# A change to a kernel

A Trainium2 kernel in raw Bass. Each change is traced through the code before it is run; then its result is given, and at the end why.

## The inputs

From the reference program:

~~~python
D_MODEL = 1024
BATCH = 1
SEQ = 256
DEPTH = 2
N_MIXERS = 2
RET_QK_DIM = 256
RET_HEADS = D_MODEL // RET_QK_DIM
RET_V_DIM = 2 * RET_QK_DIM
RET_QK = RET_HEADS * RET_QK_DIM
RET_V = RET_HEADS * RET_V_DIM
RET_CHUNK = 128
ROPE_BASE = 10000.0
DILATED_PAIRS = ((128, 1), (512, 4), (2048, 16))
ATT_GROUPS = 3
ATT_HEAD_DIM = 64
ATT_HEADS = D_MODEL // ATT_HEAD_DIM
ATT_GROUP_W = ATT_HEADS * ATT_HEAD_DIM
BAND_BLOCK = 128
NUM_BUCKETS = 32
MAX_DISTANCE = 2048
D_FF = ((8 * D_MODEL + 3 * 256 - 1) // (3 * 256)) * 256
DEEPNORM_ALPHA = (2 * DEPTH) ** 0.25
DEEPNORM_BETA = (8 * DEPTH) ** -0.25
LN_EPS = 1e-5
GN_EPS = 1e-5
GRID_W = 64
CTX_LEN = 256
N_EVEN = (DEPTH + 1) // 2
N_ODD = DEPTH // 2
C_HYENA = D_MODEL // 2
C_NA = D_MODEL - C_HYENA
NA_HEAD_DIM = 32
NA_HEADS = C_NA // NA_HEAD_DIM
NA_WIN_R = 8
NA_WIN_C = 16
NA_QB = 16
NA_BAND = NA_QB + NA_WIN_C
HYENA_ORDER = 2
HYENA_SHORT = 3
HYENA_EMB = 33
HYENA_BANDS = (HYENA_EMB - 1) // 2
HYENA_FILTER_HID = 64
def setup_inputs(seed=0):
    out = dict(first_inputs(seed))
    for name, value in second_inputs(seed + 1).items():
        if name != "x":
            out[name + "_2"] = value
    return out
def setup_inputs(seed=0):
    import zlib
    import numpy as np
    out = dict(_drawn_inputs(seed))
    spreads = {}
    factors = {'rel_bias': 2.976,
     'hy_f_b1_2': 2.698,
     'hy_f_b2_2': 2.713,
     'hy_f_freq_2': 8.0,
     'na_rpb_2': 2.863,
     'b_router_2': 2.837,
     'final_g_2': 8.535,
     'hy_short_b_2': 2.808}
    for name, (base, spread) in spreads.items():
        noise = np.random.default_rng([zlib.crc32(name.encode()), seed]).standard_normal(out[name].shape)
        drawn = base * np.exp(spread * noise) if base else spread * noise
        out[name] = __import__('jax').numpy.asarray(drawn.astype(out[name].dtype))
    for name, factor in factors.items():
        out[name] = (out[name] * factor).astype(out[name].dtype)
    return out
~~~

## The kernel

This version passes the check below. Parts that the changes do not touch are left out, as marked.

~~~python
from contextlib import ExitStack
import numpy as np
import concourse.bass as bass
from concourse import mybir
F32 = mybir.dt.float32
ALU = mybir.AluOpType
ACT = mybir.ActivationFunctionType
AX_X = mybir.AxisListType.X
P = 128
T = 256
TT = T // P
D = 1024
KD = D // P
RING = 3
RING_E = 6
SPLIT = 4
HALF = 1024
AHEAD = 2
# ... lines 19 to 44 left out
FIRST_BLOCK = {}
_n = 0
for _name, _count in STREAM:
    FIRST_BLOCK[_name] = _n
# ... lines 49 to 51 left out
SLOT_OF, LANDING = [], []
# ... lines 53 to 75 left out
HERE = At()
class Signal:
    def __init__(self, sem, stages, credits=0):
        self.sem = sem
# ... lines 80 to 83 left out
            total += count
    def after(self, stage, k=0):
        return self.base[stage] + k + 1
ACT_STAGE = {"m1": 0, "m3": 1}
# ... lines 88 to 101 stand in the diff
    first = 9 * (h // 4 + 1) + (0, 3, 5, 7)[h % 4]
    return tuple(range(first, first + (3, 2, 2, 2)[h % 4]))
def build(nc, a, out):
    ctx = ExitStack()
    with ctx:
# ... lines 107 to 110 left out
        FR = mybir.dt.float32r
        raw3 = sb("raw3", [P, RING, SLOT])
        w_hi = sb("w_hi", [P, SPLIT, HALF], FR)
        w_lo = sb("w_lo", [P, SPLIT, HALF], FR)
        x_hi = sb("x_hi", [P, KD, T], FR)
# ... lines 116 to 150 left out
        ps = ctx.enter_context(nc.psum_tensor("ps", [P, 8, BANK], F32))
# ... lines 152 to 201 left out
        y_dft = carve(4096, 4, 2, P)
        z_eo = carve(5120, 2, 2, T)
# ... lines 204 to 207 left out
        z_sd = work[:, :, 512:1024].rearrange("p t (f c) -> p t f c", f=2)
# ... lines 209 to 215 left out
        z_u = carve(9216, TT, T)
# ... lines 217 to 271 left out
        def raw(s):
            return raw3[:, s, :] if s < RING else m_raw[:, s - RING, :]
# ... lines 274 to 280 left out
        hi_ready = sem("hi_ready")
        split_ready = sem("split_ready")
        split_free = sem("split_free")
# ... lines 284 to 297 left out
        fm_hi = Signal(sem("fm_hi"), CUT)
# ... lines 299 to 314 left out
        PROJ = [("ret_in", 24), ("att_in", 36), ("w_in", 16), ("four_a", 8), ("four_y", 4)]
        proj_saved = Signal(sem("proj_saved"), PROJ, credits=6)
# ... lines 317 to 367 left out
        tok_saved = sem("tok_saved")
# ... lines 369 to 371 left out
        conv_f, conv_y, conv_t, conv_out = sem("conv_f"), sem("conv_y"), sem("conv_t"), sem("conv_out")
        conv_kept, waves_mixed, sides_mixed, filters_mixed = (sem("conv_kept"), sem("waves_mixed"), sem("sides_mixed"),
# ... lines 374 to 377 left out
        def used(stage, n):
            return SPLIT + 2 * (FIRST_BLOCK[stage] + n) + 2
# ... lines 380 to 383 left out
        def _(sp):
            rows = a["stream"].rearrange("n p w -> p n w")
            def load(stage, n, at=HERE, item=None):
                b = FIRST_BLOCK[stage] + n
                if b < RING:
                    pass
                elif b < FIRST_BLOCK["moe"]:
                    sp.wait_ge(split_ready, at.plus(2 * (b - RING) + 2, 12))
                elif n < RING_E and at.e is None:
                    sp.wait_ge(split_ready, 2 * (b - n))
                    if n == 0:
                        sp.wait_ge(x_ready.sem, x_ready.after("m2", 1))
                else:
                    sp.wait_ge(split_ready, at.plus(2 * (b - RING_E) + 2, 12, 84))
                first = at.plus(b, 6) if item is None else item * MOE_BLOCKS + at.plus(b, 6)
                src = rows[:, b, :] if at.i is None and item is None else rows[:, bass.ds(first, 1), :]
                dst = raw(SLOT_OF[b])
                if at.i is not None or item is not None:
                    dst = dst.rearrange("p (k w) -> p k w", k=1)
                sp.dma_start(dst, src).then_inc(landed[SLOT_OF[b]], 16)
# ... lines 404 to 424 left out
            for b in range(6):
                load("w_in", b)
            def nat_stack(h):
                if h <= 2:
                    sp.wait_ge(proj_saved.sem, proj_saved.after("w_in", 5))
# ... lines 430 to 432 left out
                for i, (k, q) in enumerate(((n_k_hi, n_q_hi), (n_k_hi, n_q_lo), (n_k_lo, n_q_hi))):
                    rows = slice(i * NHD, (i + 1) * NHD)
# ... lines 435 to 438 left out
            for b in range(5):
                if b == 3:
                    nat_stack(1)
                    nat_stack(2)
                load("w_in", 6 + b)
            for h in range(3, NH):
# ... lines 445 to 452 stand in the diff
            load_glu("moe", 7, False, HERE, 0)
            sp.wait_ge(table_ready, 1)
            count = sp.value_load(table[0:1, ITEMS - 1:ITEMS], min_val=EXPERTS, max_val=ITEMS - 1)
# ... lines 456 to 458 left out
            for b in range(AHEAD):
                sp.wait_ge(split_ready, count * 84 + (2 * (FIRST_BLOCK["moe"] + b - RING_E) + 2))
                sp.dma_start(raw(b), rows[:, FIRST_BLOCK["moe"] + b, :]).then_inc(landed[b], 16)
            sp.wait_ge(x_ready.sem, x_ready.after("fin", 0))
            sp.dma_start(out[0:P, :], work[:, 0, :]).then_inc(out_done, 16)
            for half in range(2):
                c = slice(half * BANK, half * BANK + BANK)
# ... lines 466 to 469 left out
        def _(pool):
# ... lines 471 to 532 left out
            pool.dma_start(y_dft, a["dft"]).then_inc(aux["hyena_in"], 16)
# ... lines 534 to 558 left out
                nc.gpsimd.tensor_tensor(rows, rows, n_mask.unsqueeze(1).broadcast_to([P, 6, GRID_W]), ALU.add
                                        ).then_inc(bias_masked, 1)
            def mix_filters(o):
                pool.wait_ge(hy_act, 14 + 4 * o)
# ... lines 563 to 580 stand in the diff
                    nat_bias(h + 1)
# ... lines 582 to 591 stand in the diff
            load_modulation(2, 0, ADA_SLOTS)
            load_gate(1, (x_summed.sem, x_summed.after("mix", 1)))
            load_modulation(2, ADA_SLOTS)
            load_modulation(3)
# ... lines 596 to 601 left out
        def _(pe):
            mm = nc.tensor.matmul
            def half_block(stage, n, half, at=HERE):
                m = 2 * (FIRST_BLOCK[stage] + n) + half
                pe.wait_ge(split_ready, at.plus(m + 1, 12, 84))
                return w_hi[:, m % SPLIT, :], w_lo[:, m % SPLIT, :]
            def cut_block(stage, n, at=HERE):
                return [[v.rearrange("p (k w) -> p k w", k=4) for v in half_block(stage, n, h, at)] for h in range(2)]
            def mm3(dst, lhs, rhs, start, stop):
                mm(dst, lhs[0], rhs[0], start=start, stop=False)
                mm(dst, lhs[0], rhs[1], start=False, stop=False)
                return mm(dst, lhs[1], rhs[0], start=False, stop=stop)
            def x_tile(k, t):
                return x_hi[:, k, t * P:(t + 1) * P], x_lo[:, k, t * P:(t + 1) * P]
            def x_all(k):
                return x_hi[:, k, :], x_lo[:, k, :]
            def column_tile(w, k, cols):
                return w[k // 4][0][:, k % 4, cols], w[k // 4][1][:, k % 4, cols]
# ... lines 620 to 645 left out
            def project_wide(stage, n, g, tiles, shift=0, after_quarter=None, banks=None, after_half=None, after_third=None,
                             tile_summed=None):
                base = PROJ_BASE[stage]
                for t in range(len(tiles)):
                    if banks is None:
                        pe.wait_ge(proj_saved.sem, base + g + t + 1)
                    else:
                        pe.wait_ge(proj_saved.sem, proj_saved.after(stage, RET_PRIOR[g - 8] + t))
                for q in range(4):
# ... lines 655 to 662 left out
                    last.then_inc(split_free, 1)
# ... lines 664 to 669 left out
            def accumulate(stage, n, lhs, k0, start, stop, at=HERE, tiles=TT):
                for k in range(2):
# ... lines 672 to 677 left out
                    last.then_inc(split_free, 1)
            def accumulate_last(stage, n, lhs, k0, start=False):
# ... lines 680 to 689 left out
                last.then_inc(split_free, 2)
            def wait_acc(stage):
                pe.wait_ge(acc_read.sem, acc_read.base[stage])
            def glu(stage, units, odd, tiles, lhs, at=HERE, per_item=0, after_first=None, in_second=None,
# ... lines 694 to 696 left out
                def columns(n, q0, bank, at):
                    for q in (q0, q0 + 1):
# ... lines 699 to 704 left out
                        last.then_inc(split_free, 1)
                def first_columns(n, b):
                    w = []
                    for t in range(tiles):
# ... lines 709 to 715 left out
                        for half in range(2):
# ... lines 717 to 724 left out
                            if t:
                                last.then_inc(split_free, 1)
# ... lines 727 to 775 left out
                if odd:
# ... lines 777 to 783 left out
                    last.then_inc(split_free, 2)
# ... lines 785 to 789 left out
                    last.then_inc(split_free, 2)
# ... lines 791 to 815 left out
            for b in range(8):
                w = cut_block("ret_in", b)
                g = PROJ_BASE["ret_in"] + b
                pe.wait_ge(proj_saved.sem, g + 1)
# ... lines 820 to 825 left out
                last.then_inc(split_free, 2)
# ... lines 827 to 837 left out
            def ret_values(h):
                pe.wait_ge(st_saved, h + 1)
                pe.wait_ge(proj_saved.sem, proj_saved.after("ret_in", 8 + 2 * h + 1))
# ... lines 841 to 893 left out
            def att_block(n):
                part, bank = n % 9 // 3, 6 + n % 2
                w = cut_block("att_in", n)
                if n >= 2:
                    pe.wait_ge(proj_saved.sem, proj_saved.after("att_in", n - 2))
# ... lines 899 to 908 left out
                last.then_inc(split_free, 2)
            def att_scores(h):
                quad, f = h // 4, h % 4 // 2
                pe.wait_ge(proj_saved.sem, proj_saved.after("att_in", 9 * quad + 5))
# ... lines 913 to 935 left out
            def att_mix(h):
                quad = h // 4
                if h % 4 == 0:
                    pe.wait_ge(proj_saved.sem, proj_saved.after("att_in", 9 * quad + 8))
# ... lines 940 to 952 left out
            def quad_turn(quad):
                pe.wait_ge(att_scaled, 2 * quad + 2)
                if quad == 0:
                    pe.wait_ge(proj_saved.sem, proj_saved.after("att_in", 34))
                elif quad == 1:
                    pe.wait_ge(proj_saved.sem, proj_saved.after("att_in", 35))
# ... lines 959 to 966 left out
            def quad_out(b, t, between=None):
# ... lines 968 to 970 left out
                for k in range(2):
# ... lines 972 to 975 left out
                    if t:
                        last.then_inc(split_free, 1)
# ... lines 978 to 1044 left out
            def filter_spectrum(i):
                o, part, f = i // 4, i % 4 // 2, i % 2
                src = y_h[:, f, 2 * o + 1, :] if part else y_sum[:, o, f, :]
                mm(ps[:, SPECTRUM_BANK[i], :], y_dft[:, part, f, :], src, start=True, stop=True).then_inc(hy_pe, 1)
# ... lines 1049 to 1068 left out
            def columns_256(n, bank):
                w = cut_block("w_in", n)
                for f in range(2):
                    for k in range(KD):
                        if n == 0 and f == 0 and k % 2 == 0:
                            pe.wait_ge(fm_saved.sem, fm_saved.after("m0", k // 2))
                        last = mm3(ps[:, bank, f * T:(f + 1) * T], column_tile(w, k, slice(f * P, (f + 1) * P)), x_all(k),
                                   k == 0, k == KD - 1)
                last.then_inc(split_free, 2)
            pe.wait_ge(hy_act, 14)
            pe.wait_ge(proj_saved.sem, g0 + 1)
# ... lines 1080 to 1087 left out
            pe.wait_ge(proj_saved.sem, g0 + 2)
            columns_256(1, in_bank(1))
            pe.wait_ge(fm_saved.sem, fm_saved.after("mc", 3))
            pe.wait_ge(hy_act, 18)
            for n in range(2):
                w = cut_block("w_in", 2 + n)
                for f in range(2):
                    g = 2 + 2 * n + f
                    pe.wait_ge(proj_saved.sem, g0 + g + 1)
                    wf = [column_tile(w, k, slice(f * P, (f + 1) * P)) for k in range(KD)]
                    for k in range(KD):
                        mm3(ps[:, in_bank(g), 0:T], wf[k], x_all(k), k == 0, k == KD - 1)
                    for k in range(KD):
                        last = mm3(ps[:, in_bank(g), T:2 * T], wf[k], (h_hi[:, k, :], h_lo[:, k, :]),
                                   k == 0, k == KD - 1)
# ... lines 1103 to 1127 stand in the diff
                                                   z[:, 2 * half + c, t:T:2], ident)
# ... lines 1129 to 1148 stand in the diff
                            last = mm(ps[:, BACK_BANK[s], c * T + t * P:c * T + (t + 1) * P],
                                      z_sd[:, part, t, c * P:(c + 1) * P], y_dft[:, 2 + part, t, :],
                                      start=part == 0, stop=part == 1)
                last.then_inc(conv_t, 1)
            def nat_scores(h, it):
                if h:
                    pe.wait_ge(negmax.sem, negmax.after("nat", 2 * (h - 1) + it))
                if h == 0:
                    q = [v[0:NHD, 0, it * P:(it + 1) * P] for v in (n_q_hi, n_q_lo)]
                    k = [v[0:NHD, 0, :] for v in (n_k_hi, n_k_lo)]
                    mm3(ps[:, it, :], q, k, True, True).then_inc(scored.sem, 1)
# ... lines 1160 to 1191 left out
            def first_scores():
                pe.wait_ge(proj_saved.sem, proj_saved.after("w_in", 5))
# ... lines 1194 to 1198 left out
            project_wide("w_in", 4, 6, tok_tiles + ctx_tiles, shift=2, after_quarter=first_scores, after_third=first_turn,
                         tile_summed=values_summed)
            for h in range(NH):
                if h:
                    nat_turn(h, 0)
                    nat_turn(h, 1)
# ... lines 1205 to 1219 stand in the diff
                    conv_turn(TOKEN_HEAD.index(h))
            pe.wait_ge(fm_saved.sem, fm_saved.after("hy", 3))
            wait_acc("mix_out")
            accumulate("mix_out", 0, x_tile, 0, True, False)
            accumulate("mix_out", 1, x_tile, 2, False, False)
            pe.wait_ge(fm_saved.sem, fm_saved.after("nat", 0))
            accumulate("mix_out", 2, x_tile, 4, False, False)
            pe.wait_ge(fm_saved.sem, fm_saved.after("nat", 1))
            accumulate_last("mix_out", 3, x_tile, 6)
# ... lines 1229 to 1235 left out
            for g in range(4):
                pe.wait_ge(modulated.sem, modulated.after("m2", g))
                for t in range(TT):
                    i = 2 * g + t
                    if i >= 4:
                        pe.wait_ge(proj_saved.sem, proj_saved.after("four_a", i - 4))
# ... lines 1242 to 1245 left out
            for d in range(KD):
                q = d // 2
                if d % 2 == 0:
                    pe.wait_ge(proj_saved.sem, proj_saved.after("four_a", 4 + q))
# ... lines 1250 to 1259 left out
            for b in range(3):
                pe.wait_ge(proj_saved.sem, proj_saved.after("four_y", b))
                accumulate("fourier", b, x_tile, 2 * b, b == 0, False)
            pe.wait_ge(proj_saved.sem, proj_saved.after("four_y", 3))
# ... lines 1264 to 1372 left out
        def _(act):
# ... lines 1374 to 1378 left out
            def ahead(stage, n, at=HERE, halves=(0, 1)):
                b = FIRST_BLOCK[stage] + n + AHEAD
                act.wait_ge(landed[SLOT_OF[b]],
                            at.plus(LANDING[b], 32 if b < FIRST_BLOCK["moe"] else 16, 112))
                for h in halves:
                    m = 2 * (b) + h
                    act.wait_ge(split_free, at.plus(m + 1, 12, 84))
                    nc.scalar.activation(w_hi[:, m % SPLIT, :], raw(SLOT_OF[b])[:, h * HALF:(h + 1) * HALF], ACT.Copy
                                         ).then_inc(hi_ready, 1)
# ... lines 1388 to 1457 left out
            def glu(stage, units, odd, tiles, at=HERE, per_item=0, after_turn=None, in_second=None,
# ... lines 1459 to 1463 left out
                def high(u, at, width=4):
                    act.wait_ge(h_turned.sem, at.plus(h_turned.after(stage, u), 1, per_item))
                    src = psf[:, 6 * BANK:6 * BANK + width * tiles * P].rearrange("p (f t) -> p f t", f=width)
                    nc.scalar.activation(h_hi[:, 0:width, 0:tiles * P], src, ACT.Copy).then_inc(h_high.sem, 1)
                def silu(u, n, at, width=512):
                    act.wait_ge(split_free, at.plus(used(stage, n), 12, 84))
# ... lines 1470 to 1516 left out
            for b in range(8):
                ahead("ret_in", b)
                act.wait_ge(split_free, used("ret_in", b))
                nc.scalar.activation(r_raw[:, b, :, :].rearrange("p f t -> p (f t)"), ps[:, 2 + (g0 + b) % 6, :],
                                     ACT.Copy).then_inc(proj_saved.sem, 1)
# ... lines 1522 to 1525 left out
            for nb in range(8):
# ... lines 1527 to 1532 left out
                act.wait_ge(split_free, used("ret_in", 8 + 2 * nb + 1))
                for t in range(TT):
                    dst = (r_v if nb < 4 else r_gate)[:, t, (nb % 4) * BANK:(nb % 4 + 1) * BANK]
                    nc.scalar.activation(dst, ps[:, 4 + 2 * (nb % 2) + t, :], ACT.Copy if nb < 4 else ACT.Silu
                                         ).then_inc(proj_saved.sem, 1)
# ... lines 1538 to 1554 left out
            def att_high(n):
# ... lines 1556 to 1558 left out
                act.wait_ge(split_free, used("att_in", n))
# ... lines 1560 to 1655 left out
            def spectrum_kept(i):
# ... lines 1657 to 1659 left out
                nc.scalar.activation(dst, ps[:, SPECTRUM_BANK[i], :], ACT.Copy).then_inc(hy_act, 1)
# ... lines 1661 to 1684 left out
            for n in range(2):
                ahead("w_in", n)
                act.wait_ge(split_free, used("w_in", n))
# ... lines 1688 to 1694 left out
            for n in range(2):
                ahead("w_in", 2 + n)
                act.wait_ge(split_free, used("w_in", 2 + n))
                for f in range(2):
                    nc.scalar.activation(n_k_hi[:, 2 * n + f, :], in_bank(2 + 2 * n + f), ACT.Copy).then_inc(in_hi, 1)
            def z_middle(i):
                act.wait_ge(split_free, used("w_in", 6 + i))
                for f in range(2):
                    c = 2 * i + f
                    ins = nc.scalar.activation(z[:, c, :], ps[:, Z_BANK[i], f * T:(f + 1) * T], ACT.Identity,
                                               bias=col("short_b", c), scale=col("short_w", 3 * c + 1))
                ins.then_inc(in_hi, 1)
            def conv_tokens(s):
# ... lines 1708 to 1710 left out
                nc.scalar.activation(z_u[:, :, :].rearrange("p t c -> p (t c)"), ps[:, TOKEN_BANK[s], :], ACT.Copy
                                     ).then_inc(tok_saved, 1)
            def conv_keep(s):
                act.wait_ge(conv_f, s + 1)
                if s:
# ... lines 1716 to 1725 stand in the diff
                act.wait_ge(negmax.sem, negmax.after("nat", 2 * h + it))
                p = n_p[:, it, :]
                nc.scalar.activation(p, p, ACT.Exp, bias=a_stat[:, it, h:h + 1], scale=-1.0,
                                     accum_out=a_stat[:, 2 + it, h:h + 1]).then_inc(probs.sem, 1)
            def nat_probs(h, it):
# ... lines 1731 to 1734 left out
                nc.scalar.activation(n_pt_hi[:, it * BANK:(it + 1) * BANK], ps[:, 2 + it, :], ACT.Copy
                                     ).then_inc(probs_hi.sem, 1)
            def nat_parts(h):
                act.wait_ge(mixed.sem, mixed.after("nat", h))
                g, r = h // 4, h % 4 * NHD
                nc.scalar.activation(n_y[r:r + NHD, g // 2, g % 2 * T:(g % 2 + 1) * T], ps[0:NHD, 4, 0:T], ACT.Copy)
                if g and h % 4 == 0:
                    act.wait_ge(head_saved.sem, head_saved.after("nat", g - 1))
                nc.scalar.activation(n_y_low[r:r + NHD, :], ps[NHD:2 * NHD, 4, 0:T], ACT.Copy).then_inc(nat_part, 1)
# ... lines 1744 to 1749 left out
            for t in range(4):
                if t < 3:
                    act.wait_ge(values_summed, t + 1)
                else:
                    act.wait_ge(split_free, used("w_in", 5))
                nc.scalar.activation(n_v[:, t, :, 0, :], in_bank(6 + t).rearrange("p (h c) -> p h c", h=NH), ACT.Copy
                                     ).then_inc(in_hi, 1)
            ahead("w_in", 5, halves=(1,))
            for h in range(NH):
# ... lines 1759 to 1764 left out
                if h - 1 in Z_HEAD:
                    ahead("w_in", 6 + Z_HEAD.index(h - 1))
                if h in Z_HEAD:
                    z_middle(Z_HEAD.index(h))
                if h in FORWARD_HEAD:
# ... lines 1770 to 1777 stand in the diff
                nc.scalar.activation(reversed_rows(x_hi[:, 4 + 2 * pair:6 + 2 * pair, :]),
                                     n_y[:, pair, :].rearrange("p (a i) -> p a i", i=P), ACT.Copy
                                     ).then_inc(fm_hi.sem, 1)
            for b in range(3):
                ahead("mix_out", b)
# ... lines 1783 to 1791 left out
            ahead("mix_out", 3)
# ... lines 1793 to 1796 left out
            nc.scalar.activation(mod[:, 2, 16:24, 0], ps[:, 5, 32:48].rearrange("p (f c) -> p f c", c=2)[:, :, 0], ACT.Copy
                                 ).then_inc(gate_kept, 1)
            ahead("ffn2", 32)
            for q in range(8):
# ... lines 1801 to 1804 left out
                nc.scalar.activation(dst[:, 1, :, ::-1], src[:, :, 1:HALF_WAVES], ACT.Copy).then_inc(proj_saved.sem, 1)
# ... lines 1806 to 1810 left out
            nc.scalar.activation(router_cols[:, :, 0:EXPERTS], router_w[:, :, :], ACT.Copy).then_inc(router_cut, 1)
# ... lines 1812 to 1830 left out
            def item_high(nth):
                act.wait_ge(m_g_saved, 2 * nth)
                nc.scalar.activation(x_hi[:, :, 0:P], m_g[:, 1, :, :], ACT.Copy).then_inc(m_x_high, 1)
# ... lines 1834 to 1843 left out
            def weighted_high(nth):
                for half in range(2):
                    act.wait_ge(yc_weighted, nth * 2 + half + 1)
                    nc.scalar.activation(m_yc_hi[:, halves[half]], m_yc[:, halves[half]], ACT.Copy).then_inc(yc_high, 1)
            with act.Fori(0, count) as e:
                at = At(None, e)
                def next_high():
                    act.wait_ge(split_free, at.plus(used("moe", 37), 0, 84))
# ... lines 1852 to 1869 left out
        def _(dve):
# ... lines 1871 to 1876 left out
            V.memset(stat[:, 5:6], 0.0).then_inc(split_free, SPLIT)
            V.memset(stat[:, 6:7], 0.0).then_inc(silu_done.sem, 1)
            V.memset(stat[:, 7:8], 0.0).then_inc(h_cut.sem, 1)
            V.memset(stat[:, 2:3], 0.0).then_inc(proj_saved.sem, 6)
            V.memset(stat[:, 4:5], 0.0).then_inc(acc_read.sem, 4)
            def ahead(stage, n, at=HERE, halves=(0, 1)):
                b = FIRST_BLOCK[stage] + n + AHEAD
                for h in halves:
                    m = 2 * (b) + h
                    dve.wait_ge(hi_ready, at.plus(m + 1, 12, 84))
                    V.tensor_tensor(w_lo[:, m % SPLIT, :], raw(SLOT_OF[b])[:, h * HALF:(h + 1) * HALF],
                                    w_hi[:, m % SPLIT, :].bitcast(F32), ALU.subtract).then_inc(split_ready, 1)
# ... lines 1889 to 1918 left out
            def layer_norm(stage, xs, n, acc, alpha=ALPHA, by_tile=False, beside=None):
# ... lines 1920 to 1941 left out
                if by_tile:
                    def centred(t):
                        dve.wait_ge(roots.sem, roots.after(f"ln{n}", t))
                        link(V.reciprocal(stat[:, 22 + t:23 + t], stat[:, 20 + t:21 + t]))
                        V.tensor_scalar(work[:, t, :], work[:, t, :], stat[:, 12 + 2 * t:13 + 2 * t],
                                        stat[:, 22 + t:23 + t], ALU.subtract, ALU.mult).then_inc(x_ready.sem, 1)
                    centred(0)
                    dve.wait_ge(split_free, acc)
# ... lines 1950 to 1961 left out
                dve.wait_ge(split_free, acc)
# ... lines 1963 to 2017 left out
            def residual(stage, xs, acc):
                for t in range(TT):
                    if t == 0:
                        dve.wait_ge(tile_summed.sem, tile_summed.after(stage))
                    else:
                        dve.wait_ge(split_free, acc)
# ... lines 2024 to 2035 left out
            def mixer_residual():
                def weighted(t):
# ... lines 2038 to 2041 left out
                    dve.wait_ge(acc_read.sem, acc_read.after("mix_out", 2 * t + 1))
# ... lines 2043 to 2053 left out
                dve.wait_ge(tile_summed.sem, tile_summed.after("mix_out"))
# ... lines 2055 to 2231 left out
            for b in range(8):
                ahead("ret_in", b)
                dve.wait_ge(proj_saved.sem, proj_saved.after("ret_in", b))
# ... lines 2235 to 2249 left out
            def group_norm(h):
# ... lines 2251 to 2257 left out
                for t in range(TT):
# ... lines 2259 to 2261 left out
                    V.tensor_scalar(r_y[:, t, h * RDV:(h + 1) * RDV], ps[:, 1 + u % 3, :], stat[:, 12 + 2 * t:13 + 2 * t],
                                    stat[:, 22 + t:23 + t], ALU.subtract, ALU.mult).then_inc(y_read, 1)
            def gated(h):
                for t in range(TT):
                    y = r_y[:, t, h * RDV:(h + 1) * RDV]
                    dve.wait_ge(proj_saved.sem, proj_saved.after("ret_in", 16 + 2 * h + t))
# ... lines 2268 to 2295 left out
            def att_low(n):
# ... lines 2297 to 2314 left out
                ins.then_inc(proj_saved.sem, 1)
# ... lines 2316 to 2351 left out
            def quad_low(quad):
                dve.wait_ge(fm_hi.sem, fm_hi.after("att", quad))
                c = slice(2 * quad, 2 * quad + 2)
                V.tensor_tensor(reversed_rows(x_lo[:, c, :]), as_rows(a_y[:, c, :]),
                                reversed_rows(x_hi[:, c, :]).bitcast(F32), ALU.subtract).then_inc(fm_saved.sem, 1)
            def quad_add(b, t):
                if t:
                    dve.wait_ge(split_free, used("att_out", b))
# ... lines 2360 to 2425 left out
            for n in range(2):
# ... lines 2427 to 2429 left out
                V.scalar_tensor_tensor(reversed_rows(n_q_lo[:, c, :]), in_bank(n).rearrange("p (a i) -> p a i", i=P),
                                       NHD ** -0.5, reversed_rows(n_q_hi[:, c, :]).bitcast(F32), ALU.mult, ALU.subtract
                                       ).then_inc(proj_saved.sem, 1)
            for n in range(2):
                ahead("w_in", 2 + n)
                for f in range(2):
                    g = 2 + 2 * n + f
                    dve.wait_ge(in_hi, g + 1)
                    V.tensor_tensor(n_k_lo[:, g - 2, :], in_bank(g), n_k_hi[:, g - 2, :].bitcast(F32), ALU.subtract
                                    ).then_inc(proj_saved.sem, 1)
            def z_sides(i):
                dve.wait_ge(in_hi, 10 + i + 1)
                src = ps[:, Z_BANK[i], :].rearrange("p (f t) -> p f t", f=2)
# ... lines 2443 to 2448 left out
                    c = 2 * i + f
                    ins = V.scalar_tensor_tensor(z[:, c, 0:T - 1], src[:, f, 1:T], col("short_w", 3 * c + 2),
                                                 z[:, c, 0:T - 1], ALU.mult, ALU.add)
                ins.then_inc(proj_saved.sem, 1)
# ... lines 2453 to 2458 stand in the diff
                v_re, v_im = z_y[:, 0, :, :], z_y[:, 1, :, :]
                w_re, w_im = (z_eo[:, part, :, :] for part in range(2))
                V.tensor_tensor(v_re, u_re, k_re, ALU.mult)
                V.tensor_tensor(w_re, u_im, k_im, ALU.mult)
                V.tensor_tensor(v_im, u_re, k_im, ALU.mult)
                link(V.tensor_tensor(w_im, u_im, k_re, ALU.mult))
                V.tensor_tensor(v_re, v_re, w_re, ALU.subtract)
                V.tensor_tensor(v_im, v_im, w_im, ALU.add).then_inc(conv_y, 1)
            def conv_gate(s):
                o, half = s // 2, s % 2
                dve.wait_ge(conv_t, s + 1)
                dve.wait_ge(proj_saved.sem, proj_saved.after("w_in", 12 + s))
                for j in range(2):
                    c = 2 * half + j
                    z_c = z[:, c, :].rearrange("p (i t) -> p t i", t=TT)
                    ins = V.scalar_tensor_tensor(z_c, z_c, f_norm[:, 2, 4 * o + c:4 * o + c + 1],
                                                 ps[:, BACK_BANK[s], j * T:(j + 1) * T].rearrange("p (t i) -> p t i", t=TT),
                                                 ALU.mult, ALU.add)
                link(ins)
                for j in range(2):
                    c = 2 * half + j
                    V.scalar_tensor_tensor(z[:, c, :], z[:, c, :], f_norm[:, 1, 4 * o + c:4 * o + c + 1],
                                           z[:, 4 + 4 * o + c, :], ALU.mult, ALU.mult).then_inc(conv_out, 1)
            def conv_low(half):
                for c in (2 * half, 2 * half + 1):
                    dve.wait_ge(fm_hi.sem, fm_hi.after("hy", c))
                    dve.wait_ge(conv_out, 4 + c + 1)
                    V.tensor_tensor(x_lo[:, c, :], z[:, c, :], x_hi[:, c, :].bitcast(F32), ALU.subtract
                                    ).then_inc(fm_saved.sem, 1)
# ... lines 2488 to 2518 left out
            def nat_low(pair):
                dve.wait_ge(fm_hi.sem, fm_hi.after("nat", pair))
                c = slice(4 + 2 * pair, 6 + 2 * pair)
                V.tensor_tensor(reversed_rows(x_lo[:, c, :]), n_y[:, pair, :].rearrange("p (a i) -> p a i", i=P),
                                reversed_rows(x_hi[:, c, :]).bitcast(F32), ALU.subtract).then_inc(fm_saved.sem, 1)
            nat_max(0, 0)
            nat_max(0, 1)
            ahead("w_in", 4)
            nat_probs(0, 0)
            nat_probs(0, 1)
            ahead("w_in", 5, halves=(0,))
            for t in range(4):
                dve.wait_ge(in_hi, 6 + t + 1)
                V.tensor_tensor(n_v[:, t, :, 1, :], in_bank(6 + t).rearrange("p (h c) -> p h c", h=NH),
                                n_v[:, t, :, 0, :].bitcast(F32), ALU.subtract).then_inc(proj_saved.sem, 1)
            ahead("w_in", 5, halves=(1,))
            for h in range(NH):
                if h:
                    nat_probs(h, 0)
                    nat_probs(h, 1)
                if h + 1 < NH:
                    nat_max(h + 1, 0)
# ... lines 2541 to 2554 stand in the diff
                    nat_sum(h // 4)
                if h == 14:
                    nat_norm(0)
# ... lines 2558 to 2563 stand in the diff
            gate_with_bias(0)
            ahead("mix_out", 2)
            mixer_residual()
            glu("ffn2", 5, True, TT, beside=ada_ffn2)
            residual("ffn2", "ffn2", used("ffn2", 32))
# ... lines 2569 to 2571 left out
            for q in range(4):
                dve.wait_ge(four_hi, q + 1)
                c = slice(2 * q, 2 * q + 2)
                V.tensor_tensor(x_lo[:, c, :], ps[:, 4 + q, :]
                                .rearrange("p (k t) -> p k t", k=2), x_hi[:, c, :].bitcast(F32), ALU.subtract
                                ).then_inc(proj_saved.sem, 1)
# ... lines 2578 to 2591 left out
            V.tensor_tensor(router_cols[:, :, EXPERTS:], router_w[:, :, :],
                            router_cols[:, :, 0:EXPERTS].bitcast(F32), ALU.subtract).then_inc(router_cut, 1)
# ... lines 2594 to 2627 left out
            V.tensor_tensor(stat[:, 48:50], second, first, ALU.subtract).then_inc(route_var, 1)
# ... lines 2629 to 2701 left out
            def weighted_low(nth):
                for half in range(2):
                    dve.wait_ge(yc_high, nth * 2 + half + 1)
                    V.tensor_tensor(m_yc_lo[:, halves[half]], m_yc[:, halves[half]],
                                    m_yc_hi[:, halves[half]].bitcast(F32), ALU.subtract).then_inc(yc_ready, 1)
            with dve.Fori(0, count) as e:
# ... lines 2708 to 2715 left out
                def finish():
                    dve.wait_ge(split_free, at.plus(used("moe", 37), 0, 84))
# ... lines 2718 to 2722 left out
                def rows_weighted():
                    dve.wait_ge(split_free, at.plus(used("moe", 41), 0, 84))
# ... lines 2725 to 2823 left out
        quad, part, g = n // 9, n % 9 // 3, n % 3
# ... lines 2825 to 2888 left out
~~~

## The check

Each version is built for the chip and then run in the instruction-level simulator with its race detector on. The run must end, and the outputs must be finite and agree with the reference within bounds. A version can fail by a data race, a semaphore race, a deadlock, NaN or inf, wrong values, a read of memory that it has not written, or a refusal by the build. The simulator fills memory that was never written with NaN and refuses most reads of bytes that still belong to an earlier tile.

## Change 1, to the kernel above

~~~diff
--- before.py
+++ after.py
@@ -88,14 +88,14 @@
 ACT_TURNS = {"x1": 0, "x3": 3, "m1": 6, "m3": 8}
 NORM_OF = {"x1": 0, "x3": 2}
 QUAD_BANK = (6, 7, 6, 4)
-Z_BANK = (5, 6, 7, 5, 7, 7)
-TOKEN_BANK = (7, 7, 5, 7)
-FORWARD_BANK = (5, 6, 5, 6)
-BACK_BANK = (5, 6, 5, 5)
-Z_HEAD = (0, 1, 3, 6, 9, 12)
-TOKEN_HEAD = (1, 2, 7, 10)
-FORWARD_HEAD = (2, 5, 8, 11)
-BACK_HEAD = (4, 7, 10, 13)
+Z_BANK = (5, 7, 7, 5, 7, 7)
+TOKEN_BANK = (6, 5, 6, 5)
+BACK_BANK = (7, 7, 7, 5)
+Z_FIRST = (0, 1, 3, 6, 9, 12)
+Z_HEAD = (0, 2, 4, 7, 10, 13)
+TOKEN_HEAD = (1, 3, 6, 9)
+FORWARD_HEAD = (2, 4, 8, 10)
+BACK_HEAD = (5, 8, 11, 14)
 def att_blocks(h):
     if h >= 12:
         return ()
@@ -445,8 +445,8 @@
                 nat_stack(h)
                 if h == 4:
                     load("w_in", 11)
-                elif h in (5, 7, 10, 12):
-                    load("mix_out", (5, 7, 10, 12).index(h))
+                elif h in (7, 9, 12, 15):
+                    load("mix_out", (7, 9, 12, 15).index(h))
             load_glu("ffn2", 5, True)
             for b in range(4):
                 load("fourier", b)
@@ -563,18 +563,19 @@
                 nc.gpsimd.tensor_tensor(y_k[:, o, :, 1, :], y_k[:, o, :, 0, :], y_odd[o], ALU.subtract)
                 nc.gpsimd.tensor_tensor(y_k[:, o, :, 0, :], y_k[:, o, :, 0, :], y_odd[o], ALU.add
                                         ).then_inc(filters_mixed, 1)
-            def mix_waves(s):
-                pool.wait_ge(conv_kept, s + 1)
-                if s:
-                    pool.wait_ge(conv_t, s)
-                nc.gpsimd.tensor_tensor(z_sd[:, :, 0, :], z_eo[:, :, 0, :], z_eo[:, :, 1, :], ALU.add)
-                nc.gpsimd.tensor_tensor(z_sd[:, :, 1, :], z_eo[:, :, 0, :], z_eo[:, :, 1, :], ALU.subtract
-                                        ).then_inc(waves_mixed, 1)
             def mix_sides(s):
                 pool.wait_ge(conv_y, s + 1)
                 nc.gpsimd.tensor_tensor(z_sd[:, :, 0, :], z_y[:, :, 0, :], z_y[:, :, 1, :], ALU.add)
                 nc.gpsimd.tensor_tensor(z_sd[:, :, 1, :], z_y[:, :, 0, :], z_y[:, :, 1, :], ALU.subtract
                                         ).then_inc(sides_mixed, 1)
+            def split_low(n):
+                b = FIRST_BLOCK["w_in"] + n + AHEAD
+                for h in range(2):
+                    m = 2 * b + h
+                    pool.wait_ge(split_ready, m)
+                    pool.wait_ge(hi_ready, m + 1)
+                    nc.gpsimd.tensor_tensor(w_lo[:, m % SPLIT, :], raw(SLOT_OF[b])[:, h * HALF:(h + 1) * HALF],
+                                            w_hi[:, m % SPLIT, :].bitcast(F32), ALU.subtract).then_inc(split_ready, 1)
             nat_bias(0)
             for h in range(NH):
                 if h + 1 < NH:
@@ -582,10 +583,11 @@
                 nat_masked(h)
                 if h < 2:
                     mix_filters(h)
-                if h - 2 in FORWARD_HEAD:
-                    mix_waves(FORWARD_HEAD.index(h - 2))
                 if h - 3 in FORWARD_HEAD:
                     mix_sides(FORWARD_HEAD.index(h - 3))
+                if h - 3 in Z_HEAD:
+                    split_low(6 + Z_HEAD.index(h - 3))
+            split_low(11)
             load_gate(0, (fm_saved.sem, fm_saved.after("nat", 1)))
             pool.dma_start(f_cs, a["fourier"][:, 0:4, :]).then_inc(aux["fourier_in"], 16)
             pool.dma_start(f_sin, a["fourier"][:, 4, :]).then_inc(aux["fourier_in"], 16)
@@ -1103,25 +1105,30 @@
                 last.then_inc(split_free, 2)
             ctx_tiles = [lambda k, t=t: (h_hi[:, k, t * P:(t + 1) * P], h_lo[:, k, t * P:(t + 1) * P])
                          for t in range(TT)]
-            def z_block(i):
-                if i == 2:
-                    pe.wait_ge(tok_saved, 2)
-                elif i == 3:
-                    pe.wait_ge(conv_out, 2)
-                elif i == 4:
-                    pe.wait_ge(conv_kept, 2)
-                elif i == 5:
-                    pe.wait_ge(conv_kept, 4)
-                else:
-                    pe.wait_ge(proj_saved.sem, proj_saved.after("w_in", 7 + i))
-                columns_256(6 + i, Z_BANK[i])
+            def z_half(i, f):
+                if f == 0:
+                    if i < 2:
+                        pe.wait_ge(proj_saved.sem, proj_saved.after("w_in", 7 + 2 * i))
+                    elif i == 2:
+                        pe.wait_ge(proj_saved.sem, proj_saved.after("w_in", 11))
+                    elif i == 3:
+                        pe.wait_ge(waves_mixed, 2)
+                    else:
+                        pe.wait_ge(conv_out, 2 * i - 4)
+                w = cut_block("w_in", 6 + i)
+                for k in range(KD):
+                    last = mm3(ps[:, Z_BANK[i], f * T:(f + 1) * T], column_tile(w, k, slice(f * P, (f + 1) * P)), x_all(k),
+                               k == 0, k == KD - 1)
+                if f:
+                    last.then_inc(split_free, 2)
             def conv_turn(s):
                 half = s % 2
-                pe.wait_ge(proj_saved.sem, proj_saved.after("w_in", (10, 11, 13, 14)[s]))
-                if s == 1:
-                    pe.wait_ge(tok_saved, 1)
-                elif s > 1:
+                if s < 2:
+                    pe.wait_ge(proj_saved.sem, proj_saved.after("w_in", 10 + s))
+                else:
                     pe.wait_ge(conv_out, 2 * (s - 1))
+                if s:
+                    pe.wait_ge(waves_mixed, s)
                 for t in range(TT):
                     for c in range(2):
                         last = nc.tensor.transpose(ps[:, TOKEN_BANK[s], t * T + c * P:t * T + (c + 1) * P],
@@ -1129,20 +1136,23 @@
                 last.then_inc(transposed.sem, 1)
             def conv_forward(s):
                 pe.wait_ge(tok_saved, s + 1)
-                pe.wait_ge(proj_saved.sem, proj_saved.after("w_in", (11, 12, 13, 14)[s]))
-                if s == 2:
-                    pe.wait_ge(conv_out, 4)
-                if s:
-                    pe.wait_ge(conv_kept, s)
+                if s == 0:
+                    pe.wait_ge(proj_saved.sem, proj_saved.after("w_in", 10))
+                elif s == 2:
+                    pe.wait_ge(proj_saved.sem, proj_saved.after("w_in", 13))
+                else:
+                    pe.wait_ge(waves_mixed, s)
                 for part in range(2):
                     for t in range(TT):
-                        last = mm(ps[:, FORWARD_BANK[s] + part, t * T:(t + 1) * T], y_dft[:, part, t, :], z_u[:, t, :],
+                        last = mm(ps[:, 5 + part, t * T:(t + 1) * T], y_dft[:, part, t, :], z_u[:, t, :],
                                   start=True, stop=True)
                 last.then_inc(conv_f, 1)
             def conv_back(s):
                 pe.wait_ge(sides_mixed, s + 1)
-                if s == 3:
-                    pe.wait_ge(conv_out, 6)
+                if s == 1:
+                    pe.wait_ge(conv_out, 2)
+                elif s < 3:
+                    pe.wait_ge(proj_saved.sem, proj_saved.after("w_in", 12 + s))
                 for c in range(2):
                     for t in range(TT):
                         for part in range(2):
@@ -1205,15 +1215,19 @@
                 if h + 1 < NH:
                     nat_scores(h + 1, 0)
                     nat_scores(h + 1, 1)
+                if h in Z_FIRST:
+                    z_half(Z_FIRST.index(h), 0)
+                if h in FORWARD_HEAD:
+                    conv_forward(FORWARD_HEAD.index(h))
+                if h in BACK_HEAD:
+                    conv_back(BACK_HEAD.index(h))
                 if h in Z_HEAD:
-                    z_block(Z_HEAD.index(h))
-                elif h in FORWARD_HEAD:
-                    conv_forward(FORWARD_HEAD.index(h))
-                elif h in BACK_HEAD:
-                    conv_back(BACK_HEAD.index(h))
+                    z_half(Z_HEAD.index(h), 1)
                 if h == 0:
                     pe.wait_ge(proj_saved.sem, proj_saved.after("w_in", 9))
                 if h >= 14:
+                    if h == 15:
+                        pe.wait_ge(proj_saved.sem, proj_saved.after("w_in", 15))
                     nat_scale_turn(h - 14)
                 nat_mix(h)
                 if h in TOKEN_HEAD:
@@ -1716,10 +1730,10 @@
                     act.wait_ge(conv_y, s)
                 else:
                     act.wait_ge(filters_mixed, 1)
-                nc.scalar.activation(z_eo[:, :, :, :].rearrange("p k t c -> p k (t c)"),
-                                     ps[:, FORWARD_BANK[s]:FORWARD_BANK[s] + 2, :], ACT.Copy).then_inc(conv_kept, 1)
+                nc.scalar.activation(z_eo[:, 0, :, :], ps[:, 5:7, T:2 * T], ACT.Copy).then_inc(conv_kept, 1)
             def conv_high(half):
                 act.wait_ge(conv_out, 2 * half + 6)
+                act.wait_ge(split_free, used("w_in", 11))
                 for c in (2 * half, 2 * half + 1):
                     nc.scalar.activation(x_hi[:, c, :], z[:, c, :], ACT.Copy).then_inc(fm_hi.sem, 1)
             def nat_exp(h, it):
@@ -1770,8 +1784,8 @@
                     conv_keep(FORWARD_HEAD.index(h))
                 if h in TOKEN_HEAD:
                     conv_tokens(TOKEN_HEAD.index(h))
-                if h in (12, 14):
-                    conv_high(h // 2 - 6)
+                if h >= 14:
+                    conv_high(h - 14)
                 nat_parts(h)
             for pair in range(2):
                 act.wait_ge(nat_normed, pair + 1)
@@ -2453,6 +2467,12 @@
             def conv_spectrum(s):
                 o, half = s // 2, s % 2
                 dve.wait_ge(filters_mixed, o + 1)
+                dve.wait_ge(conv_kept, s + 1)
+                if s:
+                    dve.wait_ge(conv_t, s)
+                V.tensor_tensor(z_sd[:, :, 0, :], ps[:, 5:7, 0:T], z_eo[:, 0, :, :], ALU.add)
+                V.tensor_tensor(z_sd[:, :, 1, :], ps[:, 5:7, 0:T], z_eo[:, 0, :, :], ALU.subtract
+                                ).then_inc(waves_mixed, 1)
                 dve.wait_ge(waves_mixed, s + 1)
                 u_re, u_im = (z_sd[:, part, :, :] for part in range(2))
                 k_re, k_im = (y_k[:, o, part, :, half * T:(half + 1) * T] for part in range(2))
@@ -2541,14 +2561,12 @@
                     nat_max(h + 1, 1)
                 if h - 1 in FORWARD_HEAD:
                     conv_spectrum(FORWARD_HEAD.index(h - 1))
-                if h - 1 in Z_HEAD:
-                    ahead("w_in", 6 + Z_HEAD.index(h - 1))
                 if h in Z_HEAD:
                     z_sides(Z_HEAD.index(h))
-                elif h in BACK_HEAD:
+                if h in BACK_HEAD:
                     conv_gate(BACK_HEAD.index(h))
-                if h in (12, 14):
-                    conv_low(h // 2 - 6)
+                if h >= 14:
+                    conv_low(h - 14)
                 if h in (13, 14):
                     nat_scales(h - 13)
                 if h % 4 == 3:
@@ -2558,6 +2576,7 @@
             nat_norm(1)
             for pair in range(2):
                 nat_low(pair)
+            dve.wait_ge(split_ready, 2 * (FIRST_BLOCK["mix_out"] + AHEAD))
             ahead("mix_out", 0)
             mixer_scale()
             ahead("mix_out", 1)
~~~

### Trace

1. Hunks in order.
   - Tables: new `Z_BANK`, `TOKEN_BANK`, `BACK_BANK` and head tables. `Z_FIRST` is added and `FORWARD_BANK` goes.
   - SP: `mix_out` loads move to heads 7, 9, 12, 15.
   - Pool: `mix_waves` goes. `split_low` arrives and writes `w_lo`, incrementing `split_ready`.
   - PE: `z_block` becomes two `z_half` calls. The waits of `conv_turn`, `conv_forward` and `conv_back` change over banks 5, 6, 7. One wait is added at h == 15.
   - ACT: `conv_keep` copies only `ps[:, 5:7, T:2*T]`. `conv_high` moves to heads 14 and 15 with a `split_free` wait.
   - DVE: `conv_spectrum` makes the sums and increments `waves_mixed`. `ahead("w_in", 6..11)` goes, `conv_low` moves, and one `split_ready` wait is added.

2. Can DVE and Pool increments of `split_ready` mix? Let F be `FIRST_BLOCK["w_in"]`. DVE's last is `ahead("w_in", 5, halves=(1,))`, block F+7, leaving 2(F+8). `split_low(6)` has b = F+8, so its first wait is exactly 2(F+8), and its second is that plus 1. `split_low(11)` has b = F+13 and ends at 2(F+14). With twelve `w_in` blocks, `mix_out` starts at F+12, so DVE's new wait `2 * (FIRST_BLOCK["mix_out"] + AHEAD)` is 2(F+14). The hand-over is exact both ways.

3. Is `w_lo` free when Pool writes it? `split_low` waits `hi_ready` m+1. ACT gives that only after `split_free` m+1, which with four credits covers the half four back. For block F+8 that is block F+6, freed by `z_half(0, 1)`'s `then_inc(split_free, 2)`. All operands are SBUF, so GpSimd may touch them, and `w_lo` keeps its FR output type.

4. Does the ring still turn? Pool calls `split_low(6..10)` at h = 3, 5, 7, 10, 13, and 11 after the loop. ACT's `ahead` runs at h = 1, 3, 5, 8, 11, 14.
   - First: `z_half(2, 0)` at PE head 3 needs block F+8, split at Pool 3, needing PE head 0 and ACT head 1.
   - Middle: `z_half(4, 0)` at head 9 needs F+10, split at Pool 7, freed by `z_half(2, 1)` at head 4.
   - Last: `z_half(5, 0)` at head 12 needs F+11 from Pool 10, freed by `z_half(3, 1)` at head 7.
   - SP: `w_in` 11 at head 4 waits for F+8's split (Pool 3). `mix_out` 0 to 3 wait for F+9 to F+12, at Pool 5, 7, 10, 13, before SP heads 7, 9, 12, 15.
   
   Every dependency points to an earlier head, or to earlier work in the same one. The waits inside `nat_bias` and `nat_stack` are partly left out.

5. Does `Z_BANK[i]` survive two halves? The second half starts with `k == 0`, and the Trainium skill's PSUM page says a starting matmul clears the bits of its bank and quadrants, not the data. The first half is complete and occupies other columns, so its values stay. Only `f` == 1 frees the block, and `z_middle` waits for that free.

6. Banks 5 to 7, heads 0 to 5. `z_sides(i)` is `w_in` event 10+i.
   - Head 0: Z0 in bank 5 after event 7, the old guard of bank 5.
   - Head 1: Z1 in bank 7 after event 9, all four values read. Turn 0 in bank 6 after event 10.
   - Head 2: forward 0 in 5 and 6 after `tok_saved` 1 (bank 6) and event 10 (bank 5).
   - Head 3: Z2 in 7 after event 11, `z_sides(1)`. Turn 1 in 5 after `waves_mixed` 1.
   - Head 4: forward 1 after `tok_saved` 2 (bank 5) and `waves_mixed` 1 (bank 6).
   - Head 5: back 0 in 7 after event 12, `z_sides(2)`.

7. Heads 6 to 14.
   - Head 6: Z3 in 5 and turn 2 in 6, both after `waves_mixed` 2.
   - Head 8: forward 2 after `tok_saved` 3 and event 13. Back 1 in 7 after `conv_out` 2.
   - Head 9: Z4 in 7 after `conv_out` 4. Turn 3 in 5 after `waves_mixed` 3.
   - Head 10: forward 3 after `tok_saved` 4 and `waves_mixed` 3.
   - Head 11: back 2 in 7 after event 14.
   - Head 12: Z5 in 7 after `conv_out` 6.
   - Head 14: back 3 in 5 has only `sides_mixed` 4, which follows `conv_y` 4 and so `waves_mixed` 4, the last read of bank 5.
   
   Each write follows the bank's last reader.

8. ACT and DVE both read banks 5 and 6 after a forward; together that would collide, since the PSUM page counts read against read. `dve.wait_ge(conv_kept, s + 1)` puts DVE after ACT. Each sum has one PSUM input, `ps[:, 5:7, 0:T]`, the other being `z_eo[:, 0, :, :]`; both are [128, 2, 256]. Algebra: lower plus upper half, then lower minus upper, as `mix_waves` had it.

9. Scratch reuse in `conv_spectrum`: `w_re` is `z_eo[:, 0, :, :]`, just read by the sums. `dve.wait_ge(waves_mixed, s + 1)` makes DVE wait for its own subtract, so reading `z_sd` and overwriting `z_eo` are both covered. ACT's next `z_eo` write waits `conv_y` s. DVE's next `z_sd` write waits `conv_t` s, after Pool's side sums and PE's reading. For s = 1, DVE head 5 needs `conv_t` 1 from PE head 5, whose back 0 needs `conv_y` 1 from DVE head 3; no cycle.

10. `z_u`: ACT does tokens at 1, 3, 6, 9 and keeps at 2, 4, 8, 10. `conv_keep(s)` waits `conv_f` s+1 before `conv_tokens(s + 1)` in ACT's program, so no forward reads a replaced `z_u`. Sources agree as well: turns 2 and 3 wait `conv_out` 2 and 4, the gated halves.

11. `conv_high` overwrites `x_hi` chunks that z blocks still stream. `used("w_in", 11)` is reached only after `z_half(5, 1)` at head 13, so heads 14 and 15 are late enough. `conv_low` waits `fm_hi` per chunk, hence `x_lo` too. `conv_high(1)` at 15 needs `conv_out` 8 from `conv_gate(3)` at DVE 14; DVE 14's `conv_low(0)` needs only ACT 14 with `conv_out` 6. No cycle.

12. What about `nat_scale_turn`? Its body and bank are left out. Bank 7 at h == 15 is covered by event 15. Bank 6 at 14 is past its last read through `sides_mixed` 4. Bank 5 at head 14 would meet back 3, but no printed line places it there. The `transposed` counts that `conv_turn` shares with `nat_scale_turn` are also partly unseen; whether they follow `TOKEN_HEAD` cannot be read off.

13. No printed line yields a fault. The riskiest new access is DVE's read of banks 5 and 6 beside ACT's copy and PE's next turn, closed by `dve.wait_ge(conv_kept, s + 1)` and `pe.wait_ge(waves_mixed, s)`. The remaining doubt lies in the unseen bank of `nat_scale_turn` and the `transposed` counts. The forecast is that the version passes.

Verdict before the run: it passes the check (chance of passing: 79 in 100).

### Result

The version passed the check. It also gave the right result on a Trainium2 chip.

## Why change 1 passed

A near version failed with a data race:

~~~text
RaceCondition: Single-core race (core 0)
WRITE(x_hi) without proper synchronization with prior op READ(x_hi) which is PE instruction #6362, but this WRITE is only synchronized with PE instructions through #6359.
Prior Instruction I-8531 :  PE Matmult out=[dt.float32@ps_set+3584:[[4096, 128], [1, 256]]] in=[dt.float32r@x_hi_set:[[2048, 128], [1, 256]], dt.float32r@w_lo_set+2048:[[4096, 128], [1, 128]]] start_tensor_calc=False stop_tensor_calc=False tile_size=(128, 128) tile_position=(0, 0) 
[cut]
~~~

From that version to this one:

~~~diff
--- before.py
+++ after.py
@@ -1734,4 +1734,5 @@
             def conv_high(half):
                 act.wait_ge(conv_out, 2 * half + 6)
+                act.wait_ge(split_free, used("w_in", 11))
                 for c in (2 * half, 2 * half + 1):
                     nc.scalar.activation(x_hi[:, c, :], z[:, c, :], ACT.Copy).then_inc(fm_hi.sem, 1)
@@ -1784,6 +1785,6 @@
                 if h in TOKEN_HEAD:
                     conv_tokens(TOKEN_HEAD.index(h))
-                if h in (12, 15):
-                    conv_high(h // 15)
+                if h >= 14:
+                    conv_high(h - 14)
                 nat_parts(h)
             for pair in range(2):
@@ -2565,6 +2566,6 @@
                 if h in BACK_HEAD:
                     conv_gate(BACK_HEAD.index(h))
-                if h in (12, 15):
-                    conv_low(h // 15)
+                if h >= 14:
+                    conv_low(h - 14)
                 if h in (13, 14):
                     nat_scales(h - 13)
~~~

The easiest break is the overwrite of `x_hi`. `conv_high` copies gated `z` into chunks 0 to 3, while the z blocks still stream all of `x_hi` through `x_all(k)`. With half blocks, the last one runs as `z_half(5, 0)` at head 12 and `z_half(5, 1)` at head 13.

The near version called `conv_high(0)` at head 12, guarded only by `conv_out` 6. `z_half(5, 0)` waits for that same value, so nothing ordered the two.

Its message names a WRITE of `x_hi` against a PE read of chunk 0. The matmul's output offset 3584 is 7 × 512: bank 7, columns 0 to 255, a first half. Earlier bank-7 z blocks end before `conv_out` 6, since back 2 waits for event 14 (`z_sides(4)`). The reader is therefore `z_half(5, 0)`; the writer is likely `conv_high(0)`, as the cut message does not name its instruction.

Now `act.wait_ge(split_free, used("w_in", 11))` passes only after `z_half(5, 1)` increments by 2, its last matmul done. `conv_high(0)` moved from head 12 to head 14, behind that work in PE's order; `conv_high(1)` was at head 15 already. `conv_low(0)` moved with it, and `conv_low` follows through `fm_hi`. The new wait left at head 12 might stall ACT for PE's head 13 (not run).

The rule, from the message: a write needs synchronization with every prior read of those bytes by another engine.

The trace in hindsight. The forecast was right. Step 11 decided it: `x_hi` is overwritten only after block 11 is freed, exactly the near version's race. Step 13 ranked the reads of banks 5 and 6 as riskiest instead; those too are closed, by the waits it quotes.

Step 12 rested on left-out lines (the bank of `nat_scale_turn`, the `transposed` counts), and step 4 on unseen waits in `nat_bias` and `nat_stack`. The simulator pass settles these for the checker, and the separate chip run gave the right result.

To carry over. When a block's work is split into halves issued at later points, recheck every overwrite of its shared input against the last half's reads. A wait that merely releases the same reader, as `conv_out` 6 did, orders nothing between the two.
